# A change to a kernel

A Trainium2 kernel in raw Bass. Each change is traced through the code before it is run; then its result is given, and at the end why.

## The inputs

From the reference program:

~~~python
D_MODEL = 1024
BATCH = 1
SEQ = 256
DEPTH = 2
GRID_W = 64
CTX_LEN = 256
HEAD_DIM = 64
MLA_HEADS = D_MODEL // (2 * HEAD_DIM)
MLA_Q_RANK = 3 * D_MODEL // 8
MLA_KV_RANK = D_MODEL // 4
MLA_NOPE = HEAD_DIM
MLA_ROPE = HEAD_DIM // 2
MLA_QK = MLA_NOPE + MLA_ROPE
MLA_V = HEAD_DIM
NA_HEADS = D_MODEL // (2 * HEAD_DIM)
NA_WIN_ROWS = 8
NA_WIN_COLS = 16
D_IN = MLA_Q_RANK + MLA_KV_RANK + MLA_ROPE + 3 * NA_HEADS * HEAD_DIM
ROPE_THETA = 10000.0
Q_BLOCK = 128
CONV_WIDTH = 31
PEER_HEADS = 8
PEER_N_KEYS = 128
PEER_N_EXPERTS = PEER_N_KEYS * PEER_N_KEYS
PEER_TOPK = 16
PEER_KEY_DIM = 256
PEER_TOKEN_BLOCK = 128
EPS = 1e-6
CHUNK = 64
RMS_EPS = 1e-6
D_FF = 2816
DA_HEADS = 4
DA_HEAD_DIM = 64
DA_V_DIM = 2 * DA_HEAD_DIM
DA_WIDTH = DA_HEADS * DA_V_DIM
ML_HEADS = 4
ML_QK_DIM = 64
ML_V_DIM = 128
ML_WIDTH = ML_HEADS * ML_V_DIM
ML_CONV = 4
ML_QK_COLS = 2 * ML_HEADS * ML_QK_DIM
MIX_WIDTH = DA_WIDTH + ML_WIDTH
SPLIT_IDX = tuple(int(s) for s in np.cumsum(COLS)[:-1])
def setup_inputs(seed=0):
    out = dict(first_inputs(seed))
    for name, value in second_inputs(seed + 1).items():
        if name != "x":
            out[name + "_2"] = value
    return out
def setup_inputs(seed=0):
    import zlib
    import numpy as np
    out = dict(_drawn_inputs(seed))
    spreads = {}
    factors = {'g_norm1': 2.741,
     'mla_g_qa': 8.0,
     'mla_g_kva': 4.627,
     'mla_g_q': 8.0,
     'mla_g_k': 8.0,
     'na_g_q': 8.0,
     'na_g_k': 8.0,
     'na_rpb': 6.724,
     'conv_b_pw1': 18.234,
     'conv_b_ln': 8.297,
     'ml_conv_b_2': 7.95,
     'g_norm2': 3.027,
     'conv_b_dw': 8.0,
     'conv_g_ln': 2.979,
     'conv_b_pw2': 3.104}
    for name, (base, spread) in spreads.items():
        noise = np.random.default_rng([zlib.crc32(name.encode()), seed]).standard_normal(out[name].shape)
        drawn = base * np.exp(spread * noise) if base else spread * noise
        out[name] = jnp.asarray(drawn.astype(out[name].dtype))
    for name, factor in factors.items():
        out[name] = (out[name] * factor).astype(out[name].dtype)
    return out
~~~

## The kernel

This version passes the check below. Parts that the changes do not touch are left out, as marked.

~~~python
import itertools
import math
from collections import namedtuple
from contextlib import ExitStack
import numpy as np
import concourse.bass as bass
from concourse import mybir
F32 = mybir.dt.float32
F32R = mybir.dt.float32r
U32 = mybir.dt.uint32
ALU = mybir.AluOpType
ACT = mybir.ActivationFunctionType
AX_X = mybir.AxisListType.X
P = 128
D = 1024
KC = D // P
T = 256
TB = T // P
S2 = 2 * T
GRID_W = 64
H = 8
NOPE, ROPE = 64, 32
QK = NOPE + ROPE
# ... lines 24 to 44 left out
WORK_BANKS = [4, 5, 6]
ROW_RING, MOD_ROWS = 7, 80
KEPT = 7
KEPT_QUERIES = list(range(9, 16))
# ... lines 49 to 55 stand in the diff
WAVE_GROUPS = H // GROUP_HEADS
GROUPS = WAVES * WAVE_GROUPS
WAVE_PICKS = WAVE_GROUPS * TOPK
PICKS = GROUPS * TOPK
GLU_COLS = [slice(0, 160), slice(160, 256)]
OUT_COLS = [slice(0, 128), slice(128, 256)]
# ... lines 62 to 81 left out
ADA_PARTS = [(0, 0, 4), (0, 4, 12), (1, 0, 4), (1, 4, 12)]
ADA_TILES = 16
EARLY_ROWS = 5
# ... lines 85 to 87 left out
ALL_BANKS = [4, 5, 6, 7, 0, 1, 2, 3]
# ... lines 89 to 93 left out
AHEAD = 4
# ... lines 95 to 131 left out
        self.bank_set = STREAM_BANKS
# ... lines 133 to 177 left out
def gather_order():
    order = {"pe": {}, "act": {}, "dve": {}}
# ... lines 180 to 193 left out
    for part in range(3):
# ... lines 195 to 223 left out
        step, lag = CHAIN_STEP[b], PW2_LAG[b]
# ... lines 225 to 243 left out
        for part in range(3):
            put("choose", c, part, dve=beat + 1 + max(late - 4, 0) + 2 * part)
        put("exps", c, act=beat + 6 + max(late - 4, 0))
    for v in range(ALL_WAVES):
        if v:
            put("rows", v, pe=WAVE_PICKS * v - 12, act=WAVE_PICKS * v - 10)
        end = WAVE_PICKS * (v + 1)
# ... lines 251 to 257 left out
S0 num3 S1 sub2 S2 T0 S3 sub3 T1 O0 S4 T2 out4 S5 T3 O1 out5 S6 T4 out6 S7 T5 O2 sub0 out7 T6 T7 O3
out0 sub1 out1 out2 out3"""
MIX_ORDER = [(w.rstrip("0123456789"), int(w[len(w.rstrip("0123456789")):])) for w in MIX_ORDER.split()]
MIX_TILED = ("gate", "z", "vl", "vd", "out")
MIX_SPLIT = [(what, i) for what, i in MIX_ORDER if what in ("gate", "z", "vl", "vd")]
SPLITS = len(MIX_SPLIT)
# ... lines 264 to 278 stand in the diff
    for i in range(items + 1):
        if i < items:
            order.append(("T", i))
        if i >= pair and i % pair == 0:
            order.append(("O", i // pair - 1))
        if i + SOFTMAX_AHEAD < items:
            order.append(("S", i + SOFTMAX_AHEAD))
    return order
def make_plan():
    plan = Plan()
    out = {}
    plan.bank_set = [1, 2, 3]
    rows = plan.products(ADA_TILES // 4)
    plan.bank_set = [0]
    out["ada", 0] = rows, plan.product(Use(0, 0, 0))
    plan.bank_set = STREAM_BANKS
# ... lines 295 to 308 left out
    def hn(j):
        a["hn"][j] = [plan.product() for _ in range((2, 4, 4, 4, 4)[j])]
    a["t_kn"] = plan.tiles(4)
    a["kn"] = [plan.product(t) for t in a["t_kn"]]
    hn(0)
    plan.marks.append((plan.index, "values"))
    a["t_vn"] = plan.tiles(4)
    hn(1)
# ... lines 317 to 326 stand in the diff
    a["vm"] += [plan.product() for _ in range(2)]
    a["order"] = attention_order(32, 4)
    plan.bank_set = ALL_BANKS
    for step in a["order"]:
        a[step] = plan.product()
    plan.bank_set = STREAM_BANKS
    plan.marks.append((plan.index, "out"))
# ... lines 334 to 336 left out
    plan.bank_set = [1]
    a = {"norm": plan.product()}
    plan.bank_set = WORK_BANKS
    for beat in range(FIRST_BEAT, END_BEAT):
        for step in ORDER["pe"].get(beat, ()):
# ... lines 342 to 375 left out
    plan.bank_set = STREAM_BANKS
# ... lines 377 to 399 left out
        plan.bank_set = STREAM_BANKS
# ... lines 401 to 404 left out
def bass_two_blocks(nc, stream, ada_in, mod_rows_in, c_rows, x_cols, ctx_cols, cols_in, const_in, tab_attn, tab_mix, rpb_windows, keys_in, kept_in, gain_rows,
                    experts, out):
    plan, PL = make_plan()
    exp_scale_m = QK ** -0.5
    exp_scale_n = NOPE ** -0.5
    with ExitStack() as ctx:
        def sb(name, shape, dt=F32):
            return ctx.enter_context(nc.sbuf_tensor(name, shape, dt))
        def sem(name):
            return ctx.enter_context(nc.semaphore(name))
# ... lines 415 to 418 left out
        with nc.sbuf_tensor("held", [P, KC, D], F32) as held, nc.sbuf_tensor("gated", [P, 2, TOPK, WAVE], F32) as gated:
# ... lines 420 to 433 left out
        small = sb("small", [P, 256])
# ... lines 435 to 443 left out
        def bank(pr):
            return ps[:, pr.bank, :]
        def y_tok(b):
            return ps[:, 2 * b:2 * b + 2, :].rearrange("p b n -> p (b n)")
        def col(name, k=0, n=1, rows=slice(0, P)):
            return cols[rows, COL[name][0] + k:COL[name][0] + k + n]
        def const(name, rows=slice(0, P), a=0, b=None):
# ... lines 451 to 459 left out
        A = carve([("a2", KC * S2), ("ctx", KC * T), ("cq", 3 * T), ("ckv", 2 * S2), ("kr", S2),
                   ("qn", 4 * T), ("kn", 4 * S2), ("vn", 4 * S2), ("qm", H * T), ("km", H * S2), ("vm", 4 * S2),
                   ("tab", 2 * T + TB * T), ("nb", TB * H * T), ("oT", KC * T), ("pt", 2 * 4 * T), ("spare", D), ("krt", S2)])
        mod_flat = mod_rows[:, :, :].rearrange("p q n -> p (q n)")
        ada_first = [held[:, k, :] for k in range(KC)] + \
            [A[name][:, D * k:D * (k + 1)] for name, n in (("qm", 2), ("km", 4), ("vm", 2)) for k in range(n)]
        a2 = A["a2"].rearrange("p (c t) -> p c t", c=KC)
# ... lines 467 to 469 left out
        kr, kr_turn = A["kr"], A["krt"]
        qn = A["qn"].rearrange("p (c t) -> p c t", c=4)
        kn = A["kn"].rearrange("p (c t) -> p c t", c=4)
        vn = A["vn"].rearrange("p (b n) -> p b n", b=4)
        qm = A["qm"].rearrange("p (h t) -> p h t", h=H)
        km = A["km"].rearrange("p (h t) -> p h t", h=H)
        vm = A["vm"].rearrange("p (b n) -> p b n", b=4)
        cos_m, sin_m = A["tab"][:, 0:T], A["tab"][:, T:2 * T]
        na_mask = A["tab"][:, 2 * T:].rearrange("p (b k) -> p b k", b=TB)
        nb = A["nb"].rearrange("p (b r h k) -> p b r h k", b=TB, r=T // GRID_W, h=H)
# ... lines 480 to 486 stand in the diff
        p_turn = [A[name][:, 4 * T * e:4 * T * (e + 1)].rearrange("p (k t) -> p k t", k=4)
                  for name in ("ctx", "pt") for e in range(2)]
        R = carve([("keys", 2 * H * NKEY), ("hb", 2 * D), ("q", 2 * H * T), ("s", 2 * 2 * NKEY), ("s2", 2 * NKEY),
# ... lines 490 to 492 left out
                   ("diag", DIAGS * WAVE), ("y", HALF), ("uv", ARENA_PAIRS * 2 * D),
# ... lines 494 to 552 left out
        gained = M["z"][:, 0:TB * D].rearrange("p (b n) -> p b n", b=TB)
# ... lines 554 to 556 left out
        u_t = M["ut"].rearrange("p (b h) -> p b h", b=TB)
        ml_arg = M["arg"].rearrange("p (b s t) -> p b s t", b=2, s=TB)
        ml_e = M["e"].rearrange("p (b s t) -> p b s t", b=2, s=TB)
# ... lines 560 to 571 stand in the diff
            F_BASE[f] = FF_TILES * f
            W_BASE["ffn", f] = FF_TILES * f
        SPLIT_BASE, PART_BASE = {}, {}
# ... lines 575 to 577 left out
        A_BASE = {key: KC * place for place, key in enumerate(BLOCKS)}
# ... lines 579 to 593 left out
        consts_loaded = sem("consts_loaded")
# ... lines 595 to 597 left out
        table_loaded = sem("table_loaded")
# ... lines 599 to 604 left out
        row_landed = [sem(f"row_landed{r}") for r in range(ROW_RING)]
        row_dot = sem("row_dot")
# ... lines 607 to 617 left out
        latent_normed = sem("latent_normed")
        vn_ready = sem("vn_ready")
        kr_spread = sem("kr_spread")
        head_sq = sem("head_sq")
        head_normed = sem("head_normed")
        rope_done = sem("rope_done")
        nb_ready = sem("nb_ready")
# ... lines 625 to 687 left out
        def wait_product(eng, pr, i=0, back=0):
            sems = tile_done if pr.on_tile else bank_ready
            eng.wait_ge(sems[pr.unit], pr.ready_per * i + (pr.ready - back * pr.ready_per))
        def wait_taken(eng, pr, i=0):
            eng.wait_ge(bank_taken[pr.bank], pr.use + pr.per * i)
# ... lines 693 to 730 left out
        n_tiles = PL["end", phases[-1]]
        block = ctx.enter_context(nc.Block())
        @block.sync
        def _(sp):
# ... lines 735 to 779 left out
            for at, step in plan.marks + [(n_tiles, None)]:
# ... lines 781 to 787 left out
                elif step == "out":
                    wait_product(sp, PL["attn"]["vm"][3])
                    sp.wait_ge(row_dot, MOD_ROWS)
                    sp.dma_start(held[:, :, :], kept_in[0:KC].rearrange("m p n -> p m n")).then_inc(held_loaded, 16)
                elif step == "queries":
                    wait_product(sp, PL["attn"]["O", H - 1])
                    for i in range(KEPT):
                        keep(i, KC + i)
                else:
                    for e in range(2):
                        i = 2 * KEPT_GLU.index(step[2]) + e
                        wait_product(sp, PL["gather", 0]["query", 0, 1, KEPT_QUERIES[i]])
# ... lines 800 to 804 left out
        @block.gpsimd
        def _(pool):
            def weight_rows(first, end):
# ... lines 808 to 881 stand in the diff
                        pool.wait_ge(expert_ready, k // TOPK + 1)
                    if k >= PAIR_RING:
                        pool.wait_ge(v_used, k - PAIR_RING + 1)
                    if k == ARENA_PAIRS:
                        wait_product(pool, PL["gather", 0]["late", KC - 1])
# ... lines 887 to 897 left out
        def _(act):
            act.dma_start(h_res[:, :, :], x_cols).then_inc(x_loaded, 16)
            act.dma_start(con[:, :], const_in).then_inc(consts_loaded, 16)
            act.dma_start(cols[:, COLS_FIRST:NCOL], cols_in[:, COLS_FIRST:NCOL]).then_inc(consts_loaded, 16)
            def load_tables():
                n_rows = T // GRID_W
                act.dma_start(A["tab"], tab_attn).then_inc(table_loaded, 16)
# ... lines 905 to 910 left out
            act.activation(cond[:, :, 0], col("c", 0, KC), ACT.Silu).then_inc(cond_ready, 1)
            act.activation(cond[:, :, 1], col("c_ctx", 0, KC), ACT.Silu).then_inc(cond_ready, 1)
# ... lines 913 to 915 left out
            def ada(part):
                act.preload_act_table_set(ROOT_SET)
                act.wait_ge(consts_loaded, 32)
# ... lines 919 to 925 left out
            def square_input(src, key):
                act.activation(sq[:, :], src, ACT.Square).then_inc(squares_ready, 1)
            logs = [0]
            def inverse_root(pr, dst, n, rows=P):
                wait_product(act, pr)
                act.activation(dst, bank(pr)[0:rows, 0:dst.shape[-1]], ACT.Ln, scale=1.0 / n,
                               bias=const("eps", slice(0, rows))).then_inc(root_log, 1)
# ... lines 933 to 937 left out
            def shift(key, dst, shift_col):
                for c in range(KC):
                    act.wait_ge(scaled_ready, FEEDS[key] - KC + c + 1)
                    act.activation(dst(c), dst(c), ACT.Identity, bias=shift_col(c)).then_inc(a_ready, 1)
            def split_high_half(pl, i, o, half):
                t, _ = stream_tile(pl, i, o)
                part = slice(HALF * half, HALF * (half + 1))
                act.activation(w_hi[:, o % 2, part], weights[:, t.unit, part], ACT.Copy).then_inc(hi_ready, 1)
# ... lines 946 to 978 left out
            def mix_high_half(l, o, half):
                t = PL["mix", l]["t", MIX_SPLIT[o][0], MIX_SPLIT[o][1]]
                part = slice(HALF * half, HALF * (half + 1))
                act.activation(w_hi[:, o % 2, part], weights[:, t.unit, part], ACT.Copy).then_inc(mix_hi, 1)
# ... lines 983 to 985 left out
            def mix_high(l, o):
                mix_landed(l, o)
                for half in range(2):
                    if half and o - 2 < COLUMN_SPLITS:
                        wait_product(act, PL["mix", l][MIX_SPLIT[o - 2]])
# ... lines 991 to 998 left out
            def split_high_input(key, pl, gain_col):
                for c in range(KC):
# ... lines 1001 to 1006 left out
                    act.activation(a_hi[:, c, :], bank(pr)[:, T * i:T * (i + 1)], ACT.Copy,
                                   scale=gain_col(c)).then_inc(a_hi_ready, 1)
# ... lines 1009 to 1018 left out
            def square_chunks(key, added):
                for c in range(KC):
                    added(c)
                    act.activation(squares_of(key, c), h_res[:, c, norm_cols[key]], ACT.Square).then_inc(chunk_squared, 1)
            def square_block(key):
                part = norm_cols[key]
                act.activation(squares[:, :, 0:width(part)], h_res[:, :, part], ACT.Square).then_inc(block_squared, 1)
# ... lines 1026 to 1028 left out
            def attn():
# ... lines 1030 to 1035 left out
                shift("ctx", lambda c: a2[:, c, T:S2], lambda c: mod[:, 0, c, 1:2])
                act.preload_act_table(ACT.Silu)
                act.wait_ge(c_row_loaded, 16)
                act.activation(c_row, c_row, ACT.Silu).then_inc(c_row_ready, 1)
                act.preload_act_table_set(ROOT_SET)
                for m in range(3):
                    copy_product(pl["cq"][m], cq[:, m, :], bank(pl["cq"][m])[:, 0:T])
# ... lines 1043 to 1049 stand in the diff
                act.activation(sq[:, 3 * T:3 * T + 2 * S2], A["ckv"], ACT.Square).then_inc(latent_sq, 1)
                for m in range(4):
                    copy_product(pl["qn"][m], qn[:, m, :], bank(pl["qn"][m])[:, 0:T])
                inverse_root(pl["sum_cq"], rstd[:, 0, :], 3 * P)
                inverse_root(pl["sum_ckv"], kv_rstd, 2 * P)
                def head_square(j):
# ... lines 1056 to 1080 stand in the diff
                    act.activation(q_turn[NOPE:QK, 2 * j:2 * j + 2, :],
                                   bank(pr)[QK:P, :].rearrange("p (h t) -> p h t", h=2), ACT.Copy)
                    copy_product(pr, qm[0:QK, 2 * j:2 * j + 2, :],
                                 bank(pr)[0:QK, :].rearrange("p (h t) -> p h t", h=2))
                wait_taken(act, pl["qup"][3])
                head_square(2)
                def key_copy(h):
                    copy_product(pl["kup"][h], km[0:NOPE, h, :], bank(pl["kup"][h])[0:NOPE, :])
                def value_copies(b):
                    for block in (b, b + 1):
# ... lines 1091 to 1108 stand in the diff
                        ins = act.activation(probs[:, i % AHEAD, :], bank(pr), ACT.Exp,
                                             bias=neg_max[:, i:i + 1], accum_out=row_sum[:, i:i + 1])
                        taken(ins, pr)
                    else:
                        act.activation(probs[:, i % AHEAD, :], shifted[:, i % AHEAD, :], ACT.Exp, scale=-1.0,
                                       bias=neg_max[:, i:i + 1], accum_out=row_sum[:, i:i + 1]).then_inc(exp_ready, 1)
                for what, i in softmax_order(4 * H, 4):
                    pr = pl[what, i]
# ... lines 1117 to 1123 stand in the diff
            def gather():
                pl = PL["gather", 0]
                def pick(k):
                    at = k % PICKS
                    one = slice(at, at + 1)
# ... lines 1129 to 1172 left out
                def fold(v):
# ... lines 1174 to 1176 left out
                    act.activation(y_wave, ps[:, v % 2, :], ACT.Copy).then_inc(y_copied, 1)
# ... lines 1178 to 1186 left out
                def pw1(b, c):
# ... lines 1188 to 1198 left out
                    act.activation(t, t, ACT.Copy, scale=0.5, bias=0.5).then_inc(sig_ready, 1)
                def diags(b, c, part):
                    for j in range(part * TAP_PART, min(TAPS, (part + 1) * TAP_PART)):
# ... lines 1202 to 1208 left out
                        act.activation(tap_diags[:, k % TAP_DIAGS, :], const("ident"), ACT.Copy,
                                       scale=col("w_dw", TAPS * c + j)).then_inc(tap_diag, 1)
# ... lines 1211 to 1215 left out
                def var(b):
                    n = width(OUT_COLS[b])
                    act.wait_ge(centred, 3 * b + 1)
                    act.activation(squares[:, :, 0:n], acc[:, :, 0:n], ACT.Square).then_inc(centred, 1)
# ... lines 1220 to 1222 left out
                def spread(b):
                    act.wait_ge(centred, 3 * b + 3)
                    for c in range(KC):
                        act.activation(a_in[:, c, OUT_COLS[b]], acc[:, c, 0:width(OUT_COLS[b])], ACT.Silu,
                                       scale=col("g_ln", c), bias=col("b_ln", c)).then_inc(conv_act, 1)
# ... lines 1228 to 1245 left out
                square_chunks("first", lambda c: wait_taken(act, PL["attn"]["out"][c]))
# ... lines 1247 to 1310 left out
            def mix(l):
                pl = PL["mix", l]
                place = BLOCKS.index(("mix", l))
                act.dma_start(M["tab"], tab_mix).then_inc(table_loaded, 16)
# ... lines 1315 to 1333 left out
                def values_copy(dst, y0, last):
                    act.wait_ge(mix_used, halves_used(l, MIX_SPLIT.index(last) + 1))
                    for b in range(TB):
                        act.activation(dst[:, b, :], ps[:, y0 + b, :], ACT.Copy).then_inc(v_mix, 1)
# ... lines 1338 to 1363 left out
                act.activation(small[:, 34:36], small[:, 32:34], ACT.Exp).then_inc(lam_exp, 1)
# ... lines 1365 to 1442 left out
        def _(pe):
            def claim(pr, i=0):
                if pr.use > 1:
                    pe.wait_ge(bank_taken[pr.bank], pr.use - 1 + pr.per * i)
# ... lines 1447 to 1510 left out
            def ada(part):
# ... lines 1512 to 1514 left out
                pe.wait_ge(consts_loaded, 32)
# ... lines 1516 to 1528 left out
            def attn():
                pl = PL["attn"]
                def head_sums(j):
                    rows, src, width = heads[j][0:3]
                    pe.wait_ge(head_sq, j + 1)
# ... lines 1534 to 1537 left out
                lat = lambda k: a2[:, k, 0:T]
# ... lines 1539 to 1546 left out
                pe.wait_ge(a_ready, FEEDS["ctx"])
# ... lines 1548 to 1553 left out
                linear(t, bank(pr)[NOPE:P, :], both, b=2 * ROPE).then_inc(tile_done[t.unit], 1)
                for m, t in enumerate(pl["t_qn"]):
                    pr = pl["qn"][m]
                    claim(pr)
                    linear(t, bank(pr)[:, 0:T], lat).then_inc(tile_done[t.unit], 1)
# ... lines 1559 to 1577 left out
                pe.wait_ge(latent_normed, 2)
# ... lines 1579 to 1603 left out
                def values_up(first):
                    for b in range(first, first + 2):
                        pr = pl["vm"][b]
                        claim(pr)
                        for k, t in enumerate(pl["t_kvup"]):
                            ins = pe.matmul(bank(pr), ckv[:, k, P * b:P * (b + 1)],
# ... lines 1610 to 1634 stand in the diff
                            rows = slice(64 * (h % 2), 64 * (h % 2) + 64)
                            q, k = qn[rows, (h - H) // 2, P * qb:P * (qb + 1)], kn[rows, (h - H) // 2, :]
                        finish(pe.matmul(bank(pr), q, k, start=True, stop=True), pr)
                    elif what == "T":
                        pe.wait_ge(probs_ready, i + 1)
                        turn(pr, [(bank(pr)[:, P * k:P * (k + 1)], probs[:, i % AHEAD, P * k:P * (k + 1)], P)
# ... lines 1641 to 1652 left out
                wait_taken(pe, pl["O", H - 1])
# ... lines 1654 to 1881 left out
            def mix(l):
# ... lines 1883 to 1890 left out
                def split_columns(what, c):
                    o, pr = MIX_SPLIT.index((what, c)), pl[what, c]
                    dst = bank(pr)[:, 0:T]
# ... lines 1894 to 1936 left out
                def spread(h):
                    pr = pl["spread", h]
                    claim(pr)
                    finish(pe.matmul(bank(pr), const("sel", slice(0, ML_H), P * h, P * (h + 1)),
                                     grow[0:ML_H, 7:9, :], start=True, stop=True), pr)
# ... lines 1942 to 1962 left out
                def scores(i):
                    h, qb = i // 2, i % 2
# ... lines 1965 to 2013 left out
        def _(dve):
            order = {"n": 0, "i": None, "per": 0}
            def link(ins):
                ins.then_inc(dve_order, 1)
                order["n"] += 1
                n = order["n"]
                dve.wait_ge(dve_order, n if order["i"] is None else order["i"] * order["per"] + n)
# ... lines 2021 to 2026 left out
            dve.wait_ge(consts_loaded, 32)
# ... lines 2028 to 2035 left out
            def ada(part):
                pr = PL["ada", part][1]
                l, first, end = ADA_PARTS[part]
# ... lines 2039 to 2041 left out
                ins = dve.tensor_tensor(mod[:, l, first:first + n],
                                        bank(pr)[:, 0:2 * n].rearrange("p (m e) -> p m e", e=2), bias, ALU.add)
                taken(ins, pr)
                wait_taken(dve, pr)
                gains(part)
            def row_dots(first, end):
                if first == 0:
# ... lines 2049 to 2055 stand in the diff
            def add_bias(l, first, n):
                link(dve.tensor_tensor(mod[:, l, first:first + n, 0], mod[:, l, first:first + n, 0],
                                       col("b_ada", 48 * l + first, n), ALU.add))
            def ada_rows(part):
                l, first, end = ADA_PARTS[part]
                first, n = 4 * first, 4 * (end - first)
                dve.wait_ge(row_dot, sum(ROW_TILES[0:part]))
# ... lines 2063 to 2118 left out
            def post_rows(s):
# ... lines 2120 to 2124 left out
                for b in range(TB):
# ... lines 2126 to 2128 left out
                    dve.scalar_tensor_tensor(out=h_tok[:, b, :], in0=gained[:, b, :], scalar=row_root[:, 3, b:b + 1],
                                             in1=h_tok[:, b, :], op0=ALU.mult, op1=ALU.add).then_inc(rows_added, 1)
# ... lines 2131 to 2135 left out
            def attn():
# ... lines 2137 to 2139 left out
                apply_norm("ctx", pl["norm"][1], lambda c: ctx_t[:, c, :], lambda c: gain[:, 1, c:c + 1],
                           lambda c: a2[:, c, T:S2], scaled_ready)
                row_dots(0, 24)
                for pr, r, src, n, g in ((pl["sum_cq"], rstd[:, 0, :], cq, 3, "g_qa"),
                                         (pl["sum_ckv"], kv_rstd, ckv, 2, "g_kva")):
                    wait_taken(dve, pr)
                    for c in range(n):
                        ins = dve.scalar_tensor_tensor(out=src[:, c, :], in0=src[:, c, :], scalar=col(g, c), in1=r,
# ... lines 2148 to 2162 stand in the diff
                        wait_taken(dve, pr)
                        ins = dve.scalar_tensor_tensor(out=src[:, part], in0=src[:, part],
                                                       scalar=gain_col, in1=r, op0=ALU.mult,
# ... lines 2166 to 2186 stand in the diff
                        dve.reduce_max(neg_max[:, i:i + 1], bank(pr), AX_X, negate=True).then_inc(max_ready, 1)
                    else:
                        s = shifted[:, i % AHEAD, :]
                        by_row = lambda x: x[:, 0:T].rearrange("p (r k) -> p r k", k=GRID_W)
                        link(dve.tensor_tensor_reduce(by_row(s), by_row(bank(pr)), nb[:, qb, :, h - H, :], -1.0, HIGHEST,
                                                      ALU.add, ALU.min, raw_max[:, i:i + 1]))
                        taken(dve.tensor_tensor_reduce(s[:, T:S2].rearrange("p (b n) -> p b n", b=2),
# ... lines 2194 to 2198 left out
                def normalise(i):
                    if i < 2 * H:
                        wait_taken(dve, pl["S", i])
                    else:
                        dve.wait_ge(exp_ready, i - 2 * H + 1)
                    link(dve.reciprocal(row_sum[:, i:i + 1], row_sum[:, i:i + 1]))
                    dve.tensor_scalar(probs[:, i % AHEAD, :], probs[:, i % AHEAD, :], row_sum[:, i:i + 1], None,
                                      ALU.mult).then_inc(probs_ready, 1)
                for i in range(SOFTMAX_AHEAD):
                    row_max(i)
                for i in range(4 * H):
# ... lines 2210 to 2215 stand in the diff
                    taken(dve.scalar_tensor_tensor(out=x, in0=bank(pr)[:, 0:P], scalar=mod[:, 0, 16 + m, 0:1],
                                                   in1=x, op0=ALU.mult, op1=ALU.add), pr)
                wait_taken(dve, pl["out"][7])
            def gather():
                pl = PL["gather", 0]
# ... lines 2221 to 2240 left out
                def choose(c, part):
# ... lines 2242 to 2264 left out
                    dve.scalar_tensor_tensor(out=expert[:, TOPK * at:TOPK * (at + 1)], in0=pick[:, 0],
                                             scalar=float(NKEY), in1=pick[:, 1], op0=ALU.mult,
                                             op1=ALU.add).then_inc(expert_ready, 1)
# ... lines 2268 to 2289 left out
                def late(m):
# ... lines 2291 to 2294 left out
                    dve.scalar_tensor_tensor(out=x, in0=bank(pr)[:, P * (m % 4):P * (m % 4 + 1)],
                                             scalar=mod[:, 0, 16 + m, 0:1], in1=x, op0=ALU.mult,
                                             op1=ALU.add).then_inc(late_added, 1)
# ... lines 2298 to 2302 left out
                def late_mods(_):
                    ada_rows(2)
                    ada_rows(3)
                    dve.tensor_scalar(half_bias, col("b_pw1", 8, 8), 0.5, None, ALU.mult).then_inc(half_bias_ready, 1)
                    dve.tensor_tensor(pw2_bias, col("b_pw2", 0, 8), mod[:, 1, 16:24, 0], ALU.mult).then_inc(biases_ready, 1)
# ... lines 2308 to 2362 left out
                def spread(b):
                    n = width(OUT_COLS[b])
                    wait_taken(dve, pl["var", b])
                    part = acc[:, :, 0:n]
                    dve.tensor_tensor(part, part, rstd[:, 0, OUT_COLS[b]].unsqueeze(1).to_broadcast([P, KC, n]),
                                      ALU.mult).then_inc(centred, 1)
                def pw2(b, m):
# ... lines 2370 to 2374 left out
                    dve.tensor_tensor(x, x, tmp, ALU.add).then_inc(chunk_added, 1)
# ... lines 2376 to 2440 left out
            def mix(l):
# ... lines 2442 to 2453 left out
                dve.reduce_sum(small[:, 32:34], tmp, AX_X).then_inc(lam_sum, 1)
# ... lines 2455 to 2511 left out
                dve.tensor_scalar(g(2), g(2), 1.0, None, ALU.add).then_inc(gate_e1, 1)
# ... lines 2513 to 2519 left out
                dve.wait_ge(table_loaded, 16 * (2 + l))
# ... lines 2521 to 2556 left out
                def chunk_arguments(h):
                    pr = pl["spread", h]
                    wait_product(dve, pr)
                    dve.tensor_tensor(ml_arg[:, h % 2], bank(pr)[:, 0:T].unsqueeze(1).to_broadcast([P, TB, T]),
                                      causal, ALU.add).then_inc(ml_arg_ready, 1)
# ... lines 2562 to 2631 left out
    part = w[:, P * m:P * (m + 1)]
# ... lines 2633 to 2658 left out
    for first in (672, 1184):
# ... lines 2660 to 2771 left out
    for half in range(2):
        rows = slice(NOPE + half * ROPE // 2, NOPE + (half + 1) * ROPE // 2)
        tab_attn[rows, 0:T] = np.cos(ang)
        tab_attn[rows, T:2 * T] = (2 * half - 1) * np.sin(ang)
    first = np.clip(t % GRID_W - WIN_COLS // 2, 0, GRID_W - WIN_COLS)[:, None]
# ... lines 2777 to 2793 left out
    plan, _ = make_plan()
# ... lines 2795 to 2835 left out
~~~

## The check

Each version is built for the chip and then run in the instruction-level simulator with its race detector on. The run must end, and the outputs must be finite and agree with the reference within bounds. A version can fail by a data race, a semaphore race, a deadlock, NaN or inf, wrong values, a read of memory that it has not written, or a refusal by the build. The simulator fills memory that was never written with NaN and refuses most reads of bytes that still belong to an earlier tile.

## Change 1, to the kernel above

~~~diff
--- before.py
+++ after.py
@@ -49,7 +49,8 @@
 KEPT_AT = 23777
 KEPT_GLU = [7]
 ROW_TILES = [4 * (end - first) for _, first, end in [(0, 4, 12), (1, 0, 4), (1, 4, 12)]]
-SPREAD_AT, BIAS_AT, TURN_AT = 30, [40, 50], 66
+BIAS_AT = [30, 40, 50]
+DEFERRED_ROWS, LAST_ROWS = 74, 77
 WAVE = 32
 WAVES = T // WAVE
 GROUP_HEADS = P // WAVE
@@ -264,15 +265,22 @@
 COLUMN_SPLITS = sum(what in ("gate", "z") for what, _ in MIX_SPLIT)
 MIX_BANKS = {"gate": [0], "S": [4], "T": [6], "O": [7], "sub": [7]}
 SUB_ORDER = [2, 3, 0, 1]
+def head_block(i):
+    if i < 2 * H:
+        return i // 2, i % 2
+    return 2 * (i // 4) + i % 2, i % 4 // 2
 def attention_order(items, pair):
     order = [("S", i) for i in range(AHEAD)]
     for i in range(items + 1):
         if i < items:
             order.append(("T", i))
+        ahead = i + AHEAD
+        if ahead < 2 * H:
+            order.append(("S", ahead))
+        elif ahead < items and ahead % 2 == 0:
+            order += [("S", ahead), ("S", ahead + 1)]
         if i >= pair and i % pair == 0:
             order.append(("O", i // pair - 1))
-        if i + AHEAD < items:
-            order.append(("S", i + AHEAD))
     return order
 def softmax_order(items, pair):
     order = [("S", i) for i in range(SOFTMAX_AHEAD)]
@@ -317,10 +325,10 @@
     a["t_qup"] = plan.tiles(3)
     a["qup"] = [plan.product() for _ in range(3)] + [plan.product(a["t_qup"][2])]
     a["t_kvup"] = [Kept(KEPT + k, 1) for k in range(2)]
+    plan.bank_set = ALL_BANKS
     a["kup"] = [plan.product() for _ in range(4)]
     hn(2)
     a["kup"] += [plan.product() for _ in range(4)]
-    plan.bank_set = ALL_BANKS
     hn(3)
     a["vm"] = [plan.product() for _ in range(2)]
     hn(4)
@@ -480,7 +488,7 @@
         nb_flat = A["nb"].rearrange("p (b n) -> p b n", b=TB)
         oT = A["oT"].rearrange("p (c t) -> p c t", c=KC)
         hn_buf = [sq[:, :], sq[:, :], sq[:, :], A["a2"][:, 0:KC * T], A["a2"][:, KC * T:2 * KC * T]]
-        q_turn = A["a2"][:, KC * T:2 * KC * T].rearrange("p (h t) -> p h t", h=H)
+        q_turn = A["vm"].rearrange("p (h t) -> p h t", h=H)
         probs = A["a2"][:, 0:AHEAD * S2].rearrange("p (b k) -> p b k", b=AHEAD)
         shifted = A["a2"][:, AHEAD * S2:2 * AHEAD * S2].rearrange("p (b k) -> p b k", b=AHEAD)
         kv_rstd = A["ctx"][:, S2:2 * S2]
@@ -560,12 +568,16 @@
         ml_w = M["w"].rearrange("p (b s t) -> p b s t", b=2, s=TB)
         ml_emn = M["emn"].rearrange("p (b t) -> p b t", b=2)
         ml_den = M["den"].rearrange("p (b t) -> p b t", b=2)
-        Q_TURNED = 14
+        KEYS_TURNED, QUERIES_TURNED = 1, 2
+        rot = slice(NOPE, QK)
         heads = [(P, A["qn"], NOPE, "na_g_q"), (P, A["kn"], NOPE, "na_g_k"), (QK, A["qm"][0:QK, :], QK, "g_q"),
                  (QK, A["km"][0:QK, 0:4 * S2], QK, "g_k"), (QK, A["km"][0:QK, 4 * S2:8 * S2], QK, "g_k")]
         halves = lambda a: [a[:, 0:D], a[:, D:2 * D]]
         c_row = mod_flat[:, 0:D]
         row_ring = halves(A["oT"]) + halves(A["pt"]) + [A["spare"], mod_flat[:, D:2 * D], A["ctx"][:, D:2 * D]]
+        last_rows = [A["ctx"][:, 0:D], A["spare"], mod_flat[:, D:2 * D]]
+        def row_place(k):
+            return row_ring[k % ROW_RING] if k < LAST_ROWS else last_rows[k - LAST_ROWS]
         mod_at = [(l, m) for l, first, end in ADA_PARTS[1:] for m in range(4 * first, 4 * end)]
         W_BASE, F_BASE = {}, {}
         for f in range(2 * LAYERS):
@@ -808,74 +820,28 @@
                 for k in range(first, end):
                     if k == 6:
                         pool.wait_ge(scaled_ready, FEEDS["ctx"])
-                    if k >= ROW_RING:
+                    if k == LAST_ROWS:
+                        pool.wait_ge(latent_normed, 2)
+                    elif k > LAST_ROWS:
+                        pool.wait_ge(row_dot, k - len(last_rows) - 1 + 1)
+                    elif k >= ROW_RING:
                         pool.wait_ge(row_dot, k - ROW_RING + 1)
-                    pool.dma_start(row_ring[k % ROW_RING], mod_rows_in[k]).then_inc(row_landed[k % ROW_RING], 16)
+                    pool.dma_start(row_place(k), mod_rows_in[k]).then_inc(row_landed[k % ROW_RING], 16)
             def attn():
-                roped = [0]
-                def rope_step(ins):
-                    ins.then_inc(rope_done, 1)
-                    roped[0] += 1
-                    pool.wait_ge(rope_done, roped[0])
-                rot = slice(NOPE, QK)
-                rope_cos, rope_sin = A["ctx"][rot, 0:T], A["ctx"][rot, T:2 * T]
-                def rope_tables(which):
-                    rope_step(pool.tensor_scalar(rope_cos, cos_m[rot], col(which, rows=rot), None, ALU.mult))
-                    rope_step(pool.tensor_scalar(rope_sin, sin_m[rot], col(which + "_turn", rows=rot), None, ALU.mult))
-                def turn_keys():
-                    x, x_turn = kr[rot, 0:T], kr_turn[rot, 0:T]
-                    rope_tables("g_k")
-                    rope_step(pool.tensor_tensor(x_turn, x_turn, rope_sin, ALU.mult))
-                    rope_step(pool.tensor_tensor(x, x, rope_cos, ALU.mult))
-                    rope_step(pool.tensor_tensor(x, x, x_turn, ALU.add))
-                    rope_step(pool.tensor_scalar(kr[rot, T:S2], kr[rot, T:S2], col("g_k", rows=rot), None, ALU.mult))
-                    rope_tables("g_q")
-                def turn_queries(h0, step):
-                    part = slice(h0, h0 + 4)
-                    x, x_turn = qm[rot, part, :], q_turn[rot, part, :]
-                    wide = lambda tab: tab.unsqueeze(1).to_broadcast([ROPE, 4, T])
-                    if step == 0:
-                        rope_step(pool.tensor_tensor(x_turn, x_turn, wide(rope_sin), ALU.mult))
-                    elif step == 1:
-                        rope_step(pool.tensor_tensor(x, x, wide(rope_cos), ALU.mult))
-                    else:
-                        rope_step(pool.tensor_tensor(x, x, x_turn, ALU.add))
-                def spread_keys(j):
-                    for c, pr in enumerate(PL["attn"]["hn"][j]):
-                        wait_taken(pool, pr)
-                        rope_step(pool.tensor_tensor(km[rot, 4 * (j - 3) + c, :], kr[rot, :],
-                                                     hn_buf[j][rot, S2 * c:S2 * (c + 1)], ALU.mult))
                 pool.wait_ge(ada_landed[ADA_TILES // 2 - 2], 32)
                 weight_rows(0, EARLY_ROWS)
                 pool.wait_ge(mod_turned, 4)
                 pool.dma_start(c_row, c_rows).then_inc(c_row_loaded, 16)
-                weight_rows(EARLY_ROWS, SPREAD_AT)
-                wait_taken(pool, PL["attn"]["kr"])
-                pool.wait_ge(consts_loaded, 32)
-                pool.tensor_copy(km[NOPE:QK, :, :], kr[NOPE:QK, :].unsqueeze(1).to_broadcast([ROPE, H, S2])) \
-                    .then_inc(kr_spread, 1)
+                weight_rows(EARLY_ROWS, BIAS_AT[0])
                 pool.wait_ge(bias_loaded, 16 * T // GRID_W)
                 pool.wait_ge(table_loaded, 16)
-                pool.wait_ge(kr_spread, 1)
                 for b in range(TB):
-                    weight_rows(SPREAD_AT if b == 0 else BIAS_AT[b - 1], BIAS_AT[b])
+                    weight_rows(BIAS_AT[b], BIAS_AT[b + 1])
                     if b:
                         pool.wait_ge(nb_ready, b)
                     mask = na_mask[:, b].rearrange("p (r k) -> p r k", k=GRID_W).unsqueeze(2)
                     pool.tensor_tensor(nb[:, b], nb[:, b], mask.to_broadcast([P, T // GRID_W, H, GRID_W]), ALU.add).then_inc(nb_ready, 1)
-                weight_rows(BIAS_AT[-1], TURN_AT)
-                pool.wait_ge(nb_ready, TB)
-                turn_keys()
-                pool.wait_ge(head_sq, 3)
-                first = TURN_AT
-                for h0 in (0, 4):
-                    for step in range(3):
-                        turn_queries(h0, step)
-                        weight_rows(first, min(first + 2, MOD_ROWS))
-                        first += 2
-                weight_rows(first, MOD_ROWS)
-                spread_keys(3)
-                spread_keys(4)
+                weight_rows(BIAS_AT[-1], MOD_ROWS)
             def gather():
                 for k in range(ALL_PICKS):
                     if k % TOPK == 0:
@@ -1043,7 +1009,7 @@
                 for m in range(2):
                     copy_product(pl["ckv"][m], ckv[:, m, :], bank(pl["ckv"][m]))
                 wait_product(act, pl["kr"])
-                act.activation(kr_turn[NOPE:QK, :], bank(pl["kr"])[QK:P, :], ACT.Copy)
+                act.activation(kr_turn[rot, 0:T], bank(pl["kr"])[QK:P, 0:T], ACT.Copy)
                 copy_product(pl["kr"], kr[NOPE:QK, :], bank(pl["kr"])[NOPE:QK, :])
                 wait_taken(act, pl["kr"])
                 act.activation(sq[:, 0:3 * T], A["cq"], ACT.Square).then_inc(latent_sq, 1)
@@ -1056,25 +1022,30 @@
                     rows, src = heads[j][0:2]
                     if j in (1, 2):
                         act.wait_ge(head_normed, j)
-                    if j == 4:
-                        act.wait_ge(rope_done, Q_TURNED)
+                    if j >= 3:
+                        rows, src = NOPE, src[0:NOPE]
                     act.activation(hn_buf[j][0:rows, 0:src.shape[-1]], src, ACT.Square).then_inc(head_sq, 1)
-                def head_root(j, between=None):
+                spread = lambda x: x[rot, :].unsqueeze(1).to_broadcast([ROPE, H // 2, S2])
+                def head_root(j, first=0, end=None):
                     rows, src, width = heads[j][0:3]
-                    for c, pr in enumerate(pl["hn"][j]):
+                    for c, pr in list(enumerate(pl["hn"][j]))[first:end]:
                         inverse_root(pr, hn_buf[j][0:rows, c * 512:(c + 1) * 512], width, rows)
-                        if between is not None:
-                            between(c)
                 head_square(0)
                 for m in range(4):
                     copy_product(pl["kn"][m], kn[:, m, :], bank(pl["kn"][m]))
                 head_root(0)
                 wait_taken(act, pl["kn"][3])
                 head_square(1)
+                act.wait_ge(rope_done, KEYS_TURNED)
+                for half in range(2):
+                    act.activation(km[rot, 4 * half:4 * half + 4, :], spread(kr_turn), ACT.Copy).then_inc(kr_spread, 1)
                 head_root(1)
                 act.wait_ge(tile_done[pl["t_vn"][3].unit], pl["t_vn"][3].first)
                 for b in range(4):
                     act.activation(vn[:, b, :], ps[:, b, :], ACT.Copy).then_inc(vn_ready, 1)
+                for half in range(2):
+                    act.activation(hn_buf[3 + half].rearrange("p (h t) -> p h t", t=S2)[rot], spread(kr), ACT.Square) \
+                        .then_inc(kr_spread, 1)
                 for j in range(4):
                     pr = pl["qup"][j]
                     wait_product(act, pr)
@@ -1091,18 +1062,24 @@
                         copy_product(pl["vm"][block], vm[:, block, :], bank(pl["vm"][block]))
                 for h in range(4):
                     key_copy(h)
-                act.wait_ge(kr_spread, 1)
                 wait_taken(act, pl["kup"][3])
                 head_square(3)
-                head_root(2, lambda c: key_copy(4 + c))
+                head_root(2, 0, 2)
+                key_copy(4)
+                head_root(2, 2, 3)
+                key_copy(5)
+                head_root(2, 3, 4)
+                key_copy(6)
+                key_copy(7)
                 wait_taken(act, pl["kup"][7])
                 head_square(4)
                 head_root(3)
+                act.wait_ge(rope_done, QUERIES_TURNED)
                 value_copies(0)
                 head_root(4)
                 value_copies(2)
                 def exps(i):
-                    h, qb = i // 2, i % 2
+                    h, qb = head_block(i)
                     pr = pl["S", i]
                     act.wait_ge(max_ready, i + 1)
                     if h < H:
@@ -1117,7 +1094,8 @@
                     if what == "S":
                         exps(i)
                     elif what == "T":
-                        dst = p_turn[i // 2 % 4][:, :, P * (i % 2):P * (i % 2 + 1)]
+                        h, qb = head_block(i)
+                        dst = p_turn[h % 4][:, :, P * qb:P * (qb + 1)]
                         copy_product(pr, dst, bank(pr).rearrange("p (k t) -> p k t", k=4))
                     else:
                         copy_product(pr, oT[:, i, :], bank(pr)[:, 0:T])
@@ -1610,25 +1588,28 @@
                                             kept[t.at].rearrange("p (h n) -> p h n", h=H)[:, :, NOPE:P],
                                             start=(k == 0), stop=(k == 1))
                         finish(ins, pr)
+                pe.wait_ge(vn_ready, 4)
                 keys_up(0)
                 head_sums(2)
                 keys_up(4)
-                pe.wait_ge(vn_ready, 4)
+                pe.wait_ge(kr_spread, 4)
                 head_sums(3)
                 values_up(0)
                 head_sums(4)
                 values_up(2)
-                pe.wait_ge(head_normed, 4)
                 for what, i in pl["order"]:
                     pr = pl[what, i]
                     if what == "S":
-                        h, qb = i // 2, i % 2
+                        h, qb = head_block(i)
                         if i == 0:
-                            pe.wait_ge(rope_done, Q_TURNED + 4)
+                            pe.wait_ge(head_normed, 4)
                         if i == H:
                             pe.wait_ge(head_normed, 5)
-                            pe.wait_ge(rope_done, Q_TURNED + 8)
-                        claim(pr)
+                        if h < H:
+                            claim(pr)
+                        elif i % 2 == 0:
+                            claim(pr)
+                            claim(pl["S", i + 1])
                         if h < H:
                             q, k = qm[0:QK, h, P * qb:P * (qb + 1)], km[0:QK, h, :]
                         else:
@@ -2049,7 +2030,7 @@
                     dve.wait_ge(c_row_ready, 1)
                 for k in range(first, end):
                     l, m = mod_at[k]
-                    tile = row_ring[k % ROW_RING]
+                    tile = row_place(k)
                     dve.wait_ge(row_landed[k % ROW_RING], 16 * (k // ROW_RING + 1))
                     dve.scalar_tensor_tensor(out=tile, in0=tile, scalar=1.0, in1=c_row, op0=ALU.mult, op1=ALU.mult,
                                              accum_out=mod[:, l, m, 0:1]).then_inc(row_dot, 1)
@@ -2148,15 +2129,15 @@
                                                        op0=ALU.mult, op1=ALU.mult)
                     ins.then_inc(latent_normed, 1)
                 rows_of = lambda n: slice(0, n)
-                q_gain = small[:, 224:226]
+                q_gain = small[:, 224:227]
                 dve.tensor_scalar(q_gain[:, 0:1], col("na_g_q"), exp_scale_n, None, ALU.mult)
-                dve.memset(q_gain[NOPE:QK, 1:2], exp_scale_m)
+                dve.memset(q_gain[rot, 1:2], exp_scale_m)
+                dve.memset(q_gain[rot, 2:3], 1.0)
+                dve.tensor_scalar(q_gain[0:NOPE, 2:3], col("g_k", rows=slice(0, NOPE)), 1.0, None, ALU.mult)
                 link(dve.tensor_scalar(q_gain[0:NOPE, 1:2], col("g_q", rows=slice(0, NOPE)), exp_scale_m, None, ALU.mult))
                 def head_apply(j):
                     rows, src, width, g = heads[j]
-                    if j >= 3:
-                        rows, src = NOPE, src[0:NOPE]
-                    gain_col = q_gain[rows_of(rows), j // 2:j // 2 + 1] if j in (0, 2) else col(g, rows=rows_of(rows))
+                    gain_col = col(g) if j == 1 else q_gain[rows_of(rows), (j + 1) // 2:(j + 1) // 2 + 1]
                     for pr_c, pr in enumerate(pl["hn"][j]):
                         part = slice(512 * pr_c, 512 * (pr_c + 1))
                         r = hn_buf[j][0:rows, part]
@@ -2166,21 +2147,44 @@
                                                        op1=ALU.mult)
                     ins.then_inc(head_normed, 1)
                     dve.wait_ge(head_normed, j + 1)
+                def turn_keys():
+                    lat, spare = kr_turn[rot, 0:T], kr_turn[rot, T:S2]
+                    wait_taken(dve, pl["kr"])
+                    dve.wait_ge(table_loaded, 16)
+                    dve.scalar_tensor_tensor(out=lat, in0=lat, scalar=col("g_k_turn", rows=rot), in1=sin_m[rot],
+                                             op0=ALU.mult, op1=ALU.mult)
+                    link(dve.scalar_tensor_tensor(out=spare, in0=kr[rot, 0:T], scalar=col("g_k", rows=rot), in1=cos_m[rot],
+                                                  op0=ALU.mult, op1=ALU.mult))
+                    link(dve.tensor_tensor(lat, lat, spare, ALU.add))
+                    dve.tensor_scalar(spare, kr[rot, T:S2], col("g_k", rows=rot), None, ALU.mult).then_inc(rope_done, 1)
+                def turn_queries():
+                    wide = lambda tab: tab[rot].unsqueeze(1).to_broadcast([ROPE, H, T])
+                    x, x_turn = qm[rot], q_turn[rot]
+                    wait_taken(dve, pl["qup"][3])
+                    dve.scalar_tensor_tensor(out=x_turn, in0=x_turn, scalar=col("g_q_turn", rows=rot), in1=wide(sin_m),
+                                             op0=ALU.mult, op1=ALU.mult)
+                    dve.wait_ge(head_sq, 3)
+                    link(dve.scalar_tensor_tensor(out=x, in0=x, scalar=col("g_q", rows=rot), in1=wide(cos_m),
+                                                  op0=ALU.mult, op1=ALU.mult))
+                    dve.tensor_tensor(x, x, x_turn, ALU.add).then_inc(rope_done, 1)
+                    dve.wait_ge(rope_done, QUERIES_TURNED)
+                turn_keys()
                 row_dots(24, 38)
                 head_apply(0)
                 row_dots(38, 46)
                 head_apply(1)
                 ada_rows(1)
-                row_dots(46, 74)
-                dve.wait_ge(rope_done, Q_TURNED)
+                row_dots(46, 62)
+                turn_queries()
+                row_dots(62, 67)
                 head_apply(2)
-                row_dots(74, 77)
+                row_dots(67, 70)
                 head_apply(3)
-                row_dots(77, MOD_ROWS)
+                row_dots(70, DEFERRED_ROWS)
                 head_apply(4)
                 dve.wait_ge(nb_ready, TB)
                 def row_max(i):
-                    h, qb = i // 2, i % 2
+                    h, qb = head_block(i)
                     pr = pl["S", i]
                     wait_product(dve, pr)
                     if h < H:
@@ -2210,6 +2214,8 @@
                     normalise(i)
                     if i + SOFTMAX_AHEAD < 4 * H:
                         row_max(i + SOFTMAX_AHEAD)
+                    if i % 2 and i // 2 < MOD_ROWS - DEFERRED_ROWS:
+                        row_dots(DEFERRED_ROWS + i // 2, DEFERRED_ROWS + i // 2 + 1)
                 for m, pr in enumerate(pl["out"]):
                     wait_product(dve, pr)
                     x = h_res[:, m, block_cols[0]]
~~~

### Trace

1. Diff in order.
   - Constants: three `BIAS_AT` stops, `DEFERRED_ROWS = 74`, `LAST_ROWS = 77`.
   - `head_block`; `attention_order` issues S in pairs from item 16.
   - `kup` and `hn(2)` products come from `ALL_BANKS`.
   - `q_turn` moves from a2 to vm.
   - `last_rows` and `row_place`: rows 77 to 79 go to ctx[0:1024], spare and mod_flat[1024:2048].
   - GpSimd loses the whole rope, the key spread and the `kr_spread` increment.
   - ScalarE: half-width `kr_turn`, four `kr_spread` increments, narrower `head_square`, new `head_root` slices, a `rope_done` wait before `value_copies(0)`.
   - `exps` and T copies go through `head_block`.
   - PE: waits moved, paired claims.
   - VectorE: three `q_gain` columns, `turn_keys`, `turn_queries`, row dots split differently, rows 74 to 79 dotted inside the softmax loop.

2. `turn_keys`: does each read have a writer? `lat` is `kr_turn[rot, 0:T]`, written by ScalarE ahead of the copy whose taken increment is awaited. `spare` is written by the second instruction before the third reads it, with a `link` between. The third is linked before the fourth overwrites `spare`. The fourth raises `rope_done` to 1 = `KEYS_TURNED`. Operand pairs all start at partition 64. `kr` stays raw, so squaring it afterwards gives the norm of the unrotated key. Closed.

3. Key spread: km[rot] takes `kr_turn` in two halves of [32, 4, 512], then hn_buf[3] and hn_buf[4] take squares in a2. Is a2 still being read by PE? ScalarE first waits for `t_vn[3]`, the last product on a2. PE waits `kr_spread` 4 (two plus two increments) before `head_sums(3)`, which needs rows 64 to 95 of hn_buf[3]. Count agrees.

4. `head_apply`: gain columns are j=0 → 0, j=2 → 3//2 = 1, j=3 and 4 → 2. Column 2 holds g_k on 0:64 and 1.0 on 64:96, so the already gained rotary rows are only scaled by the root. All 96 rows have values. Other users of small[226] lie in lines left out.

5. `q_turn` in vm: 4·512 = 2048 = 8·256 columns. ScalarE writes vm in `value_copies(0)` only after `rope_done` 2, which is the end of `turn_queries`. VectorE itself waits `qup[3]` taken and `head_sq` 3 first, and ScalarE does `head_square(2)` before that rope wait, so no cycle forms.

6. Paired S order: at i = 12, `ahead` = 16, giving T12, S16, S17, then O2. S17's bank was last T9's, eight products back. T9's copy precedes anything S17 feeds. Claims can be met.

7. Semaphore counts of the late rows. Row 77 waits `latent_normed` 2, and by queue position also row 76's `row_dot` 70. Row 78 waits 78−3−1+1 = 75, so row 74 in spare (74 % 7 = 4) is finished. Row 79 waits 76, so row 75 in mod_flat (75 % 7 = 5) is finished. Row 76 sits in slot 6, `A["ctx"][:, D:2 * D]`. Row 77 sits in `A["ctx"][:, 0:D]`. kv_rstd, columns 512 to 1023 of ctx, is dead after `latent_normed` 2.

8. Who else uses ctx once attention begins? `p_turn = [A[name][:, 4 * T * e:4 * T * (e + 1)] ... for name in ("ctx", "pt") for e in range(2)]`. With T = 256, p_turn[0] is ctx[0:1024] and p_turn[1] is ctx[1024:2048]. These are exactly the places of rows 77 and 76. Are those rows finished before the first p_turn write? The VectorE calls before the loop end at `row_dots(70, DEFERRED_ROWS)`, that is row 73. In the loop `if i % 2 and i // 2 < 6` gives i=1 row 74, i=3 row 75, i=5 row 76, i=7 row 77, i=9 row 78, i=11 row 79.

9. ScalarE side: for T0, `head_block(0)` = (0, 0), so dst is p_turn[0][:, :, 0:128], inside ctx[0:1024]. Its waits are the product of T0, which PE issues after `probs_ready` 1. That comes from normalise(0), before any deferred dot. T2 is head 1, query block 0, so it writes p_turn[1]; it needs only `probs_ready` 3.

10. Does anything order the DMA of row 77 against the T0 copy? The DMA increments `row_landed[0]` (77 % 7 = 0). VectorE waits on it only in the dot at i=7; ScalarE and PE waits shown at T0 name no row semaphore. The DMA is issued after `row_dot` 70, and the Trainium skill's DMA page says only the full completion increment shows that data has landed. So the DMA write into ctx[0:1024] and ScalarE's T0 write are unordered. Row 76's DMA and T2's copy: VectorE's wait for slot 6 at row 76 comes at i=5, after normalise(2) has already released T2. Also unordered.

11. The consumers too: the dot has `out=tile, in0=tile`, so VectorE at i=7 rewrites all of p_turn[0], which PE reads in O0 after T4. No printed wait orders that overwrite against O0's read. Were timing to line up without the detector, `mod` for rows 76 and 77 would be summed from probabilities, or head 0's probabilities would be replaced.

12. Could the overlap be closed from the other side? The `sp` wait on `row_dot` MOD_ROWS stands before the reload of held and does not hold ScalarE's T0 copy. For ctx the former code had all 80 rows dotted before the loop; the split of the dots removed that ordering, and nothing printed replaces it. The T branch shows its direct `copy_product` with no extra wait.

13. Weighing: rope, norms, banks and semaphore counts hold. The ctx overlap is present on every schedule, because the T0 write precedes row 77's dot and has no edge to its DMA. The race detector should meet that pair of writes, or the row 76 pair, before the outputs are compared. The forecast is a data race in SBUF, with wrong values behind it.

Verdict before the run: it fails with a data race (chance of passing: 5 in 100).

### Result

The version failed with a semaphore race.

~~~text
SemaphoreRace: DVE (I-18643) waits for semaphore $152 row_landed0 >= 176, which can be met by Pool (I-400) (incremented it to 176) and also by Pool (I-414) (incremented it to 192): on hardware the wait may pass after either.
~~~

## Trying a fix

DVE's wait for `row_landed0` >= 176 is row 70's: 16 * (70 // 7 + 1). Pool (I-400) is row 70's DMA; Pool (I-414), reaching 192, is row 77's, also slot 0. The change lets row 77 wait only for `latent_normed` 2; queue position adds row 76's `row_dot` 70, covering rows 0 to 69. Neither row 70's landing nor its wait is ordered before row 77. `row_dot` 71 would cure that, but steps 8 to 11 hold: rows 76 and 77 sit in ctx, which `p_turn[1]` and `p_turn[0]` take before their dots. One repair is to order each increment and leave ctx. Alternating rows 76 to 79 between spare and `mod_flat[:, D:2 * D]`, each waiting for the dot two rows back, supplies both and keeps the deferral.

~~~diff
--- before.py
+++ after.py
@@ -51,5 +51,5 @@
 ROW_TILES = [4 * (end - first) for _, first, end in [(0, 4, 12), (1, 0, 4), (1, 4, 12)]]
 BIAS_AT = [30, 40, 50]
-DEFERRED_ROWS, LAST_ROWS = 74, 77
+DEFERRED_ROWS, LAST_ROWS = 74, 76
 WAVE = 32
 WAVES = T // WAVE
@@ -576,7 +576,7 @@
         c_row = mod_flat[:, 0:D]
         row_ring = halves(A["oT"]) + halves(A["pt"]) + [A["spare"], mod_flat[:, D:2 * D], A["ctx"][:, D:2 * D]]
-        last_rows = [A["ctx"][:, 0:D], A["spare"], mod_flat[:, D:2 * D]]
+        last_rows = [A["spare"], mod_flat[:, D:2 * D]]
         def row_place(k):
-            return row_ring[k % ROW_RING] if k < LAST_ROWS else last_rows[k - LAST_ROWS]
+            return row_ring[k % ROW_RING] if k < LAST_ROWS else last_rows[(k - LAST_ROWS) % len(last_rows)]
         mod_at = [(l, m) for l, first, end in ADA_PARTS[1:] for m in range(4 * first, 4 * end)]
         W_BASE, F_BASE = {}, {}
@@ -821,8 +821,6 @@
                     if k == 6:
                         pool.wait_ge(scaled_ready, FEEDS["ctx"])
-                    if k == LAST_ROWS:
-                        pool.wait_ge(latent_normed, 2)
-                    elif k > LAST_ROWS:
-                        pool.wait_ge(row_dot, k - len(last_rows) - 1 + 1)
+                    if k >= LAST_ROWS:
+                        pool.wait_ge(row_dot, k - len(last_rows) + 1)
                     elif k >= ROW_RING:
                         pool.wait_ge(row_dot, k - ROW_RING + 1)
~~~

Rows 76 to 79 now wait for `row_dot` 75 to 78, so rows 74 to 77 have left their places, and the earlier row of each `row_landed` slot has been waited for and dotted. The dots at i=1, 3, 5 and 7 release these DMAs in turn, so no cycle forms. Rows in ctx, pt and oT end before the loop. The remaining risk is another fault in the rope or bank changes that the first message hid, or a left-out user of spare. Chance of passing: 77 in 100.

The patched version passed the check.

The pass confirms that the patch cures the semaphore race, and nothing behind it failed the check; the patched version was not run on a chip. It does not prove separately that ctx raced, since both parts ran together. All six deferred dots stay. Given up is early issue: rows 76 and 77 no longer load before the softmax loop, and rows 76 to 79 share two places.

## Why change 1 failed

Where all increments of a semaphore are DMAs' +16, as on `row_landed0`, an increment that a wait did not count is safe only when it is ordered after the wait, or after the increments that the wait counted. The Trainium skill's page "DMA: Bandwidth & Descriptors" gives the danger: with two DMAs in flight on one semaphore, the wait can pass before the earlier has fully landed. Before the change, `pool.wait_ge(row_dot, k - ROW_RING + 1)` ordered every reuse. A chip could dot a partly stale row.

The trace in hindsight. Step 7 had the decisive number, "by queue position also row 76's `row_dot` 70", but tested only whether the buffers were free. Step 10 noted that row 77 increments `row_landed[0]` and never asked which earlier row shares it. Rows 78 and 79 wait for 75 and 76, past rows 71 and 72, so only row 77 fails. Step 13's "semaphore counts hold" was thus false, and its ranking failed too: VectorE waits for row 70 in `row_dots(70, DEFERRED_ROWS)`, before the softmax loop.

The ctx overlap of steps 8 to 10 follows from the printed slices. Step 11's "No printed wait orders that overwrite against O0's read" was too strong, and so was "steps 8 to 11 hold" in the try as far as it takes in that sentence: at i=7 VectorE runs `row_max(i + SOFTMAX_AHEAD)` before the dot, and if `SOFTMAX_AHEAD` (its value is not printed) is 2 or more, that wait is for S9 or a later S product, which PE issues after O0. The message does not report the overlap, and no run shows how the detector would name it. The patched version does not have it, since rows 76 to 79 no longer use ctx.

To carry over. When a ring's buffers are replaced but its DMA semaphores are still indexed by `k % ROW_RING`, check the buffer and the semaphore separately: each new DMA whose increment the wait for the previous DMA on the same semaphore does not count must be ordered after that wait, or after that DMA's own increments.
